# A change to a kernel

A Trainium2 kernel in raw Bass. Each change is traced through the code before it is run; then its result is given, and at the end why.

## The inputs

From the reference program:

~~~python
D_MODEL = 1024
BATCH = 1
SEQ = 512
DEPTH = 1
DEC_BATCH = 8
DEC_SEQ = 16
PAST_LEN = 512
CHUNK = 64
N_MEM = 256
EPS = 1e-6
GDN_HEADS = 4
GDN_DK = 128
GDN_DV = 128
GDN_CONV = 4
GDN_QK = GDN_HEADS * GDN_DK
GDN_V = GDN_HEADS * GDN_DV
GDN_CONV_DIM = 2 * GDN_QK + GDN_V
SC_DIM = 256
SC_GROUPS = 4
SC_CONV = 3
SB_HEADS = 4
SB_DH = 64
SB_W = SB_HEADS * SB_DH
SB_BLOCK = 128
D_MIX = GDN_V + SC_DIM + SB_W
IN_SIZES = (GDN_QK, GDN_QK, GDN_V, GDN_V, GDN_HEADS, GDN_HEADS,
            SC_DIM, SC_DIM, SC_DIM, SB_W, SB_W, SB_W)
D_IN = 2 * GDN_QK + 2 * GDN_V + 2 * GDN_HEADS + 3 * SC_DIM + 3 * SB_W
MEM_HEADS = 4
MEM_DH = 128
MEM_W = MEM_HEADS * MEM_DH
D_FF = 2816
FFN_CONV = 3
kernel_name = "hybrid_streaming_encoder_step"
F32 = jnp.float32
~~~

The reference program's inputs, by name, type and shape:

~~~text
x_prompt: float32 [1, 512, 1024]
x_sample: float32 [8, 16, 1024]
mem_prompt: float32 [1, 256, 1024]
state_gdn: float32 [1, 8, 4, 128, 128]
cache_gdn_conv: float32 [1, 8, 3, 1536]
cache_sc_conv: float32 [1, 8, 2, 256]
cache_sb_k: float32 [1, 8, 512, 4, 64]
cache_sb_v: float32 [1, 8, 512, 4, 64]
cache_mem_k: float32 [1, 8, 256, 4, 128]
cache_mem_v: float32 [1, 8, 256, 4, 128]
cache_ffn_conv: float32 [1, 8, 2, 2816]
norm_mix_g: float32 [1, 1024]
w_in: float32 [1, 1024, 3592]
gdn_conv_w: float32 [1, 4, 1536]
gdn_A_log: float32 [1, 4]
gdn_dt_bias: float32 [1, 4]
gdn_norm_g: float32 [1, 128]
sc_conv_w: float32 [1, 3, 256]
sc_norm_g: float32 [1, 256]
sb_norm_g: float32 [1, 256]
w_mix_out: float32 [1, 1024, 1024]
norm_mem_g: float32 [1, 1024]
mem_in_norm_g: float32 [1, 1024]
w_mq: float32 [1, 1024, 512]
w_mk: float32 [1, 1024, 512]
w_mv: float32 [1, 1024, 512]
mq_norm_g: float32 [1, 128]
mk_norm_g: float32 [1, 128]
w_mo: float32 [1, 512, 1024]
norm_ffn_g: float32 [1, 1024]
w_gate: float32 [1, 1024, 2816]
w_up: float32 [1, 1024, 2816]
ffn_conv_w: float32 [1, 3, 2816]
w_down: float32 [1, 2816, 1024]
~~~

## The kernel

This version passes the check below. Parts that the changes do not touch are left out, as marked.

~~~python
import concourse.bass as bass
from concourse import mybir
from contextlib import ExitStack
F32 = mybir.dt.float32
F32R = mybir.dt.float32r
ALU = mybir.AluOpType
ACT = mybir.ActivationFunctionType
AX = mybir.AxisListType
P = 128
D_MODEL, SEQ, DEC_BATCH, DEC_SEQ, PAST_LEN = 1024, 512, 8, 16, 512
KD = D_MODEL // P
TOK = SEQ + DEC_BATCH * DEC_SEQ
PT = SEQ // P
NT = TOK // P
# ... lines 15 to 18 left out
SC_DIM, SB_W, SB_DH = 256, 256, 64
D_IN = 3592
D_FF = 2816
FT = D_FF // P
GAB = 2048
SCOL = GAB + 2 * HEADS
CKCOL = SCOL + 3 * SC_DIM + SB_W
# ... lines 26 to 28 left out
BLK = 2048
# ... lines 30 to 35 left out
R2 = R1 + 2 * KD * TOK * 4
R3 = R2 + 6 * BLK * 4
R5 = R3 + FT * TOK * 4
def hybrid_step(nc, A, O):
    ctx = ExitStack()
    with ctx:
# ... lines 42 to 56 left out
        mhi = at("mhi", [P, KD, N_MEM], R0, F32R)
        mlo = at("mlo", [P, KD, N_MEM], R0 + KD * N_MEM * 4, F32R)
# ... lines 59 to 62 left out
        hhi = at("hhi", [P, KD, TOK], R1, F32R)
        hlo = at("hlo", [P, KD, TOK], R1 + KD * TOK * 4, F32R)
# ... lines 65 to 80 left out
        mxhi = at("mxhi", [P, KD, TOK], R3 + 4 * TOK * 4, F32R)
        mxlo = at("mxlo", [P, KD, TOK], R1, F32R)
# ... lines 83 to 87 left out
        wraw = [at(f"wraw{n}", [P, BLK], R2 + BLK * 4 * n) for n in range(2)]
        whi = [at(f"whi{n}", [P, BLK], R2 + BLK * 4 * (2 + n), F32R) for n in range(2)]
        wlo = [at(f"wlo{n}", [P, BLK], R2 + BLK * 4 * (4 + n), F32R) for n in range(2)]
# ... lines 91 to 111 left out
        act = at("act", [P, FT, TOK], R3)
# ... lines 113 to 133 left out
        w8raw = keep("w8raw", [P, KD, 8])
        w8hi = keep("w8hi", [P, KD, 8], F32R)
        w8lo = keep("w8lo", [P, KD, 8], F32R)
# ... lines 137 to 154 left out
        etotS = keep("etotS", [P, HEADS, DEC_BATCH])
        cacheT = keep("cacheT", [P, 12, 24])
        cacheS = keep("cacheS", [P, 2, 16])
        cst = keep("cst", [P, 12, 27])
        scst = keep("scst", [P, 2, 18])
        qbl = at("qbl", [P, 2, DEC_BATCH, 32], R0 + 15456)
        fcw = at("fcw", [P, FT, 3], R5)
        cacheF = at("cacheF", [P, FT, 16], R5 + 288)
        fcst = at("fcst", [P, FT, 18], R5 + 1696)
        strow = at("strow", [27, GDN_DIM], R1 + 24576)
        scsrow = at("scsrow", [18, SC_DIM], R1 + 24576 + 6144)
        frow = at("frow", [16, D_FF], R5 + 3296)
        fsrow = at("fsrow", [18, D_FF], R5 + 3296)
        assert at_r5[0] <= 229344, at_r5[0]
        assert R5 + 3296 + D_FF * 4 <= R5 + 15360
        bank = [ctx.enter_context(nc.psum_tensor(f"bank{b}", [P, 512], F32)) for b in range(8)]
        bank_full = [sem(f"bank_full{b}") for b in range(8)]
        bank_free = [sem(f"bank_free{b}") for b in range(8)]
# ... lines 173 to 179 stand in the diff
            "yhi_ready", "ylo_ready", "xres_loaded", "gm_loaded", "f_loaded", "qsq_ready", "qr_ready", "qm_ready",
            "max_ready", "prob_ready", *[f"mc_loaded{n}" for n in range(DEC_BATCH)], "om_hi", "ffn_conv", "ffn_silu", "ahi_ready",
            "alo_ready", "out_sb", "out_mk", "out_mv", "out_rows", "out_frows", "out_pstate", "out_sstate",
            "out_y", "dve_chain", "act_chain", "pool_chain")}
        def flat(t):
            return t[:, :, :].rearrange("p a b -> p (a b)")
        def quad(b):
            return bank[b][:, :].rearrange("p (a b) -> p a b", a=4)
        def conv_s(t):
            return t[:, PAD + SEQ:PAD + SEQ + DEC_BATCH * (PAD + DEC_SEQ)].rearrange("p (b t) -> p b t", b=DEC_BATCH)
        def tri(i):
            return uptri if i < PT else up16
        def mixed(f):
            return qkvz[:, f, :] if f < 4 else yb[:, f - 4, :] if f < 6 else yc[:, f - 6, :]
        def dest1(n, mem, x):
            return mem[:, :, n * P:(n + 1) * P] if n < 2 else x[:, :, (n - 2) * P:(n - 1) * P]
        def at_banks(n):
            return 1 if SB_ITEMS[n][0] == "p" else 2
        turns = [0] * 8
        use = {}
        ring_at = [0, 0]
        ksteps = [0]
        ends = {}
        def filled(eng, key):
            b, n = use[key]
            eng.wait_ge(bank_full[b], n)
            return b
# ... lines 207 to 212 stand in the diff
                filled(eng, what)
            else:
                eng.wait_ge(s["kstep"], what)
        blocks = []
        def cols(w, c0, n=256):
            blocks.append((w[:, c0:c0 + n].rearrange("(k p) c -> p k c", p=P), KD, n))
            return len(blocks) - 1
        def rows(w, k0, nk, c0):
            blocks.append((w[k0 * P:(k0 + nk) * P, c0:c0 + 512].rearrange("(k p) c -> p k c", p=P), nk, 512))
            return len(blocks) - 1
        B_MK = [rows(A["w_mk"], k, 4, 0) for k in (0, 4)]
        B_MV = [rows(A["w_mv"], k, 4, 0) for k in (0, 4)]
        B_CQ = cols(A["w_in"], SCOL + 3 * SC_DIM)
        B_CK = [rows(A["w_in"], k, 4, CKCOL) for k in (0, 4)]
        B_SB, B_SC, B_SX = [cols(A["w_in"], SCOL + SC_DIM * n) for n in range(3)]
        B_QKV = [cols(A["w_in"], 256 * n) for n in range(6)]
        B_Z = [cols(A["w_in"], 256 * n) for n in (6, 7)]
        B_OUT = [[rows(A["w_mix_out"], k, 4, 512 * h) for k in (4, 0)] for h in range(2)]
        B_MQ = [cols(A["w_mq"], 256 * n) for n in range(2)]
        B_MO = [[rows(A["w_mo"], 0, 4, 512 * h)] for h in range(2)]
        B_GU = [(cols(A["w_gate"], 256 * n), cols(A["w_up"], 256 * n)) for n in range(FT // 2)]
        B_DN = [[rows(A["w_down"], k, min(4, FT - k), 512 * h) for k in range(0, FT, 4)] for h in range(2)]
        NB = len(blocks)
        def wv(t, i):
            _, nk, n = blocks[i]
            return t[i % 2][:, 0:nk * n].rearrange("p (k c) -> p k c", k=nk)
# ... lines 239 to 254 left out
        WOVEN = [(name, i, c) for name, i in [("sC", B_SC), ("sx", B_SX)] + [(("qkv", n), b) for n, b in enumerate(B_QKV)]
# ... lines 256 to 259 left out
        @block.tensor
        def _(pe):
            T = nc.tensor
            def take(key, long=False):
                if long:
                    b = RING + ring_at[1] % 2
                    ring_at[1] += 1
                else:
                    b = ring_at[0] % RING
                    ring_at[0] += 1
                turns[b] += 1
                use[key] = (b, turns[b])
                if turns[b] > 1:
                    pe.wait_ge(bank_free[b], turns[b] - 1)
                return b
            def done(ins, key):
                ins.then_inc(bank_full[use[key][0]], 1)
            def step(ins, key):
                ins.then_inc(s["kstep"], 1)
# ... lines 279 to 285 stand in the diff
                    bs = [take(k) for k in keys]
                    for k in range(KD):
                        for w, parts in ((wh, (hi, lo)), (wl, (hi,))):
                            for h in range(2):
                                for a in parts:
                                    ins = T.matmul(bank[bs[h]][:, 0:HALF], w[:, k, c * P:(c + 1) * P],
                                                   a[:, k, h * HALF:(h + 1) * HALF],
                                                   start=(k == 0 and w is wh and a is hi),
                                                   stop=(k == KD - 1 and w is wl))
                                if k == KD - 1 and w is wl:
# ... lines 296 to 302 stand in the diff
                    b = take((name, c, h))
                    for k in range(KD):
                        cs = slice(c * P, (c + 1) * P)
                        o = bank[b][:, 0:HALF]
                        T.matmul(o, wh[:, k, cs], hhi[:, k, hs], start=(k == 0), stop=False)
                        T.matmul(o, wh[:, k, cs], hlo[:, k, hs], start=False, stop=False)
                        ins = T.matmul(o, wl[:, k, cs], hhi[:, k, hs], start=False, stop=(k == KD - 1))
                    done(ins, (name, c, h))
                if h == 1:
                    ends[i] = ("bank", (name, 1, 1))
            def down(name, half, blks, left, tiles, ready=None, behind=lambda i: None):
                keys = [(name, half, t) for t in range(tiles)]
                bs = [take(k) for k in keys]
# ... lines 316 to 322 stand in the diff
                            ready(half, k)
                        hi, lo = left(half, k)
                        for t in range(tiles):
                            o = bank[bs[t]][:, :]
                            T.matmul(o, hi[:, t * P:(t + 1) * P], wh[:, kk, :], start=(k == 0), stop=False)
                            T.matmul(o, hi[:, t * P:(t + 1) * P], wl[:, kk, :], start=False, stop=False)
                            ins = T.matmul(o, lo[:, t * P:(t + 1) * P], wh[:, kk, :], start=False, stop=(k == nk - 1))
                            if k == nk - 1:
                                done(ins, keys[t])
                        if k < nk - 1:
                            step(ins, (name, half, k))
                        else:
                            ends[(name, half, k)] = ("bank", keys[-1])
                        k += 1
                    ends[i] = ends[(name, half, k - 1)]
                    behind(i)
            def rows_tile(name, half, blks, left, t):
                b = take((name, half, t))
                k, tt = 0, slice(t * P, (t + 1) * P)
# ... lines 342 to 348 stand in the diff
                        T.matmul(bank[b][:, :], hi[:, tt], wh[:, kk, :], start=(k == 0), stop=False)
                        T.matmul(bank[b][:, :], hi[:, tt], wl[:, kk, :], start=False, stop=False)
                        ins = T.matmul(bank[b][:, :], lo[:, tt], wh[:, kk, :], start=False, stop=(k == nk - 1))
                        k += 1
                    if t == NT - 1 and k < nk:
                        step(ins, i)
                done(ins, (name, half, t))
                if t == NT - 1:
                    ends[blks[-1]] = ("bank", (name, half, t))
            def turn_rows(kind, n, src, ready):
                pe.wait_ge(s["xn_ready"], ready)
                for g in range(2):
                    b = take((kind, n, g))
                    for j in range(4):
                        ins = T.transpose(bank[b][:, j * P:(j + 1) * P], src[:, (4 * g + j) * P:(4 * g + j + 1) * P],
                                          ident[:, :])
                    done(ins, (kind, n, g))
            def scores(n):
                kind, x, i = SB_ITEMS[n]
# ... lines 368 to 481 left out
            pe.wait_ge(s["w8_ready"], 2)
            for h in range(2):
                b = take(("gates", h))
                hs = slice(h * HALF, (h + 1) * HALF)
                for k in range(KD):
                    T.matmul(bank[b][0:8, 0:HALF], w8hi[:, k, :], hhi[:, k, hs], start=(k == 0), stop=False)
                    T.matmul(bank[b][0:8, 0:HALF], w8hi[:, k, :], hlo[:, k, hs], start=False, stop=False)
                    ins = T.matmul(bank[b][0:8, 0:HALF], w8lo[:, k, :], hhi[:, k, hs], start=False, stop=(k == KD - 1))
                done(ins, ("gates", h))
            down("ck", 0, B_CK, lambda h, k: (hhi[:, k, :], hlo[:, k, :]), NT)
# ... lines 492 to 497 left out
            across("sB", B_SB, hhi, hlo)
# ... lines 499 to 519 left out
            def squares(c):
                pe.wait_ge(s["sq_ready"], c + 1)
# ... lines 522 to 525 left out
            for j in range(4):
                across(("z", j // 2), B_Z[j // 2], hhi, hlo, (j % 2,))
# ... lines 528 to 535 left out
            pe.wait_ge(s["conv_done"], 14)
# ... lines 537 to 721 left out
            down("out", 0, B_OUT[0], left_y, NT, ready_y)
            for n in range(NT):
                rows_tile("out", 1, B_OUT[1], left_y, n)
# ... lines 725 to 826 left out
            for bt in range(DEC_BATCH):
# ... lines 828 to 839 left out
                for half in range(2):
                    b2 = take(("mo", half, n)) if kk == 0 else use[("mo", half, n)][0]
                    wh, wl = wv(whi, B_MO[half][0]), wv(wlo, B_MO[half][0])
# ... lines 843 to 855 left out
            for j in range(FT):
                ins = T.transpose(bank[b][:, 16 * j:16 * j + 16], frow[:, j * P:(j + 1) * P], ident[0:16, 0:16])
# ... lines 858 to 861 left out
            across_half(("gate", 0), B_GU[0][0], 0)
            turn_norm3(4)
            across_half(("up", 0), B_GU[0][1], 0)
# ... lines 865 to 867 left out
            across_half(("gate", 0), B_GU[0][0], 1)
            across_half(("up", 0), B_GU[0][1], 1)
            for j in range(1, FT // 2):
                across(("gate", j), B_GU[j][0], hhi, hlo)
                across(("up", j), B_GU[j][1], hhi, hlo)
            def ready_a(h, k):
                pe.wait_ge(s["alo_ready"], FT * h + k + 1)
            def left_a(h, k):
                n = (FT * h + k) % KD
                return hhi[:, n, :], hlo[:, n, :]
            down("dn", 0, B_DN[0], left_a, NT, ready_a)
            pe.wait_ge(s["ffn_conv"], FT)
            for g in range(6):
                b = take(("frow", g))
                for j in range(4 * g, min(FT, 4 * g + 4)):
                    ins = T.transpose(bank[b][0:18, (j % 4) * P:(j % 4 + 1) * P], fcst[:, j, :], ident[:, :])
                done(ins, ("frow", g))
            down("dn", 1, B_DN[1], left_a, NT, ready_a)
        @block.sync
        def _(sp):
# ... lines 888 to 894 stand in the diff
                    sp.wait_ge(s["xn_ready"], n - XIN + 1)
                src = A["mem_prompt"][n * P:(n + 1) * P, :] if n < 2 else \
                    A["x_prompt"][(n - 2) * P:(n - 1) * P, :] if n < 2 + PT else A["x_sample"]
                D(xin[n % XIN][:, :], src).then_inc(s[f"x_loaded{n % XIN}"], 16)
            load_w(0)
            load_rows(0)
            D(gmin[:, :], A["mem_in_norm_g"].partition_broadcast(P)).then_inc(s["gmin_loaded"], 16)
            load_rows(1)
            load_rows(2)
            D(gmix[:, :], A["norm_mix_g"].partition_broadcast(P)).then_inc(s["gmix_loaded"], 16)
            load_w(1)
            load_rows(3)
            load_rows(4)
            load_w(2)
            for dst, src in small:
                D(dst, src).then_inc(s["small_loaded"], 16)
            load_rows(5)
            load_rows(6)
# ... lines 913 to 915 left out
            for i in range(3, B_OUT[0][0]):
                load_w(i)
                if i == B_CK[0]:
                    for t in range(2):
                        evacuated(sp, ("mk", 0, t))
                    D(O["p_mem_k"].rearrange("(t p) c -> p t c", p=P), mkout[:, :, :]).then_inc(s["out_mk"], 16)
                    for t in range(2):
                        evacuated(sp, ("mv", 0, t))
                    D(O["p_mem_v"].rearrange("(t p) c -> p t c", p=P), memv[:, :, :]).then_inc(s["out_mv"], 16)
                if i == B_QKV[1]:
                    for t in range(NT):
                        evacuated(sp, ("ck", 0, t))
                    for col, name in ((0, "sb_k"), (256, "sb_v")):
                        D(O["p_" + name].rearrange("(t p) c -> p t c", p=P), ckv[:, 0:PT, col:col + 256])\
                            .then_inc(s["out_sb"], 16)
                        D(O["s_" + name], ckv[:, PT, col:col + 256]).then_inc(s["out_sb"], 16)
            def load_k(bt):
                D(kraw[bt][:, :, :], A["cache_sb_k"][bt].rearrange("(j p) c -> p j c", p=P))\
                    .then_inc(s[f"kc_loaded{bt}"], 16)
            def load_v(bt):
# ... lines 936 to 942 stand in the diff
                    filled(sp, (("z", 1), c, h))
            for bt in range(4, DEC_BATCH):
                load_k(bt)
            load_v(0)
            load_v(1)
            for g in range(4):
                evacuated(sp, ("strow", g))
            D(O["p_gdn_conv"], strow[0:3, :]).then_inc(s["out_rows"], 16)
            D(O["s_gdn_conv"], strow[3:27, :]).then_inc(s["out_rows"], 16)
            D(O["p_sc_conv"], scsrow[0:2, :]).then_inc(s["out_rows"], 16)
            D(O["s_sc_conv"], scsrow[2:18, :]).then_inc(s["out_rows"], 16)
            sp.wait_ge(s["out_rows"], 64)
            load_v(2)
            load_v(3)
            for n in range(2):
                filled(sp, ("kc", 2 * n + 1, 1))
                load_w(B_OUT[0][n])
            for x in (0, 1):
                passed(sp, ("av", N_P + x))
                for b2 in range(2):
                    load_v(4 + 2 * x + b2)
            evacuated(sp, ("dX", LEVELS - 1, PT - 1))
            evacuated(sp, ("dX", SAMPLE_LEVELS - 1, PT))
            for bt in range(DEC_BATCH):
                D(stS[:, bt, :, :], A["state_gdn"][bt].rearrange("h k v -> k h v")).then_inc(s["st_loaded"], 16)
            for i in B_OUT[1]:
                load_w(i)
            evacuated(sp, ("dS", PT - 1))
            D(O["p_gdn_state"].rearrange("h k v -> k h v"), stP[(PT - 1) % 2][:, :, :]).then_inc(s["out_pstate"], 16)
            for h in range(HEADS):
                for g in range(2):
                    evacuated(sp, ("dSs", h, g))
            for bt in range(DEC_BATCH):
                D(O["s_gdn_state"][bt].rearrange("h k v -> k h v"), stS[:, bt, :, :]).then_inc(s["out_sstate"], 16)
            sp.wait_ge(s["ylo_ready"], 8)
# ... lines 978 to 980 left out
            D(frow[0:16, :], A["cache_ffn_conv"].rearrange("b t c -> (b t) c")).then_inc(s["f_loaded"], 16)
# ... lines 982 to 984 left out
            for i in range(B_OUT[1][1] + 1, B_GU[0][0]):
# ... lines 986 to 989 left out
            filled(sp, (("mq", 1), 1, 1))
            for bt in range(DEC_BATCH):
                load_mem(bt, "cache_mem_k")
            for bt in range(DEC_BATCH):
                filled(sp, ("km", bt, 1))
                load_mem(bt, "cache_mem_v")
            for i in range(B_GU[0][0], B_DN[1][0] + 2):
                load_w(i)
            for g in range(6):
                evacuated(sp, ("frow", g))
            D(O["p_ffn_conv"], fsrow[0:2, :]).then_inc(s["out_frows"], 16)
            D(O["s_ffn_conv"], fsrow[2:18, :]).then_inc(s["out_frows"], 16)
            for i in range(B_DN[1][0] + 2, NB):
                load_w(i)
            for half in range(2):
                for t in range(NT):
                    evacuated(sp, ("dn", half, t))
# ... lines 1007 to 1009 left out
            for name, n in (("out_sb", 4), ("out_mk", 1), ("out_mv", 1), ("out_rows", 4), ("out_frows", 2),
                            ("out_pstate", 1), ("out_sstate", DEC_BATCH), ("out_y", 2 * NT)):
                sp.wait_ge(s[name], 16 * n)
        @block.gpsimd
        def _(pool):
# ... lines 1015 to 1025 left out
            def cut_lo(i):
                pool.wait_ge(s["w_hi_ready"], i + 1)
                G.tensor_tensor(wv(wlo, i), wv(wraw, i), wv(whi, i).bitcast(F32), ALU.subtract)\
                    .then_inc(s["w_lo_ready"], 1)
            for i in range(4):
                cut_lo(i)
            pool.wait_ge(s["w8_ready"], 1)
            G.tensor_tensor(w8lo[:, :, :], w8raw[:, :, :], w8hi[:, :, :].bitcast(F32), ALU.subtract)\
                .then_inc(s["w8_ready"], 1)
            cut_lo(4)
            cut_lo(5)
# ... lines 1037 to 1053 left out
            link(sel(out=s64, in_=s64, compare_op=ALU.is_ge, fill=0.0, base=63, pattern=[[64, 2], [0, 64]],
                     channel_multiplier=-1))
            sel(out=own8[:, :], in_=own8[:, :], compare_op=ALU.is_ge, fill=0.0, base=DEC_SEQ - 1,
                pattern=[[DEC_SEQ, DEC_BATCH]], channel_multiplier=-1)
            G.tensor_copy(lmask[:, 0, :], ident[:, :])
            for l in range(1, LEVELS):
                m = 1 << l
                v = lmask[:, l, :].rearrange("p (a b) -> p a b", b=m)
                u = uptri[:, :].rearrange("p (a b) -> p a b", b=m)
                ins = sel(out=v, in_=u, compare_op=ALU.is_ge, fill=0.0, base=0, pattern=[[-m, P // m], [0, m]],
                          channel_multiplier=1)
            link(ins)
            link(G.tensor_copy(up16[:, :], lmask[:, 4, :]))
            for l in range(LEVELS):
                up = lmask[:, l + 1, :] if l < LEVELS - 1 else uptri[:, :]
                link(G.tensor_tensor(lmask[:, l, :], up, lmask[:, l, :], ALU.subtract))
            link(G.tensor_tensor(newi[:, 0:P], same16[:, :], up16[:, :], ALU.subtract))
            for q in range(1, 8):
                link(G.tensor_tensor(newi[:, 0:16], newi[:, 0:16], newi[:, 16 * q:16 * q + 16], ALU.add))
# ... lines 1073 to 1080 stand in the diff
                    pool.wait_ge(s["lt_ready"], i - 1)
                G.tensor_tensor(scr[8 + i % 2][:, :, :], scr[4 + i % 2][:, :, :],
                                spread(tri(i)[:, :], 1, [P, HEADS, P]), ALU.mult).then_inc(s["dtu_ready"], 1)
            decays(0)
            for i in range(NT):
                if i + 1 < NT:
                    decays(i + 1)
                evacuated(pool, ("brow", i))
                link(G.tensor_tensor(XT[:, i, :, :], LT[:, i, :, :], spread(lmask[:, 0, :], 1, [P, HEADS, P]), ALU.mult))
                G.tensor_tensor(XT[:, i, :, :], spread(ident[:, :], 1, [P, HEADS, P]), XT[:, i, :, :], ALU.subtract)\
                    .then_inc(s["xt0_ready"], 1)
            for n, (l, i) in enumerate(LM_ORDER):
                if n >= 2:
                    filled(pool, ("Y",) + LM_ORDER[n - 2])
                G.tensor_tensor(scr[4 + n % 2][:, :, :], LT[:, i, :, :], spread(lmask[:, l, :], 1, [P, HEADS, P]),
                                ALU.mult).then_inc(s["lm_ready"], 1)
            for i in B_OUT[0]:
                cut_lo(i)
            evacuated(pool, ("vn", PT))
            for h in range(HEADS):
                if h >= 2:
                    filled(pool, ("dSs", h - 2, 1))
                G.tensor_tensor(vmask[h % 2][:, :, :], spread(scr[8 + PT % 2][:, h, :], 1, [P, DEC_BATCH, P]),
                                spread(own8[:, :], 2, [P, DEC_BATCH, P]), ALU.mult).then_inc(s["vm_ready"], 1)
            for n, f in enumerate(GN):
                if n == 0:
                    filled(pool, ("o", PT))
# ... lines 1108 to 1114 stand in the diff
            V = nc.scalar.activation
            e = act_e
            chain = [0]
            def link(ins):
                chain[0] += 1
                ins.then_inc(s["act_chain"], 1)
                e.wait_ge(s["act_chain"], chain[0])
            def cut_hi(i):
                e.wait_ge(w_loaded[i % 2], 16 * (i // 2 + 1))
                if i >= 2:
                    passed(e, i - 2)
                V(wv(whi, i), wv(wraw, i), ACT.Copy).then_inc(s["w_hi_ready"], 1)
            def rstd(col, n=1, width=D_MODEL):
                link(V(stat[:, 1, col:col + n], stat[:, 0, col:col + n], ACT.Ln, bias=epsc[:, :], scale=1.0 / width))
                V(stat[:, 2, col:col + n], stat[:, 1, col:col + n], ACT.Exp, scale=-0.5).then_inc(s["rstd_ready"], 1)
            def hi_part(kind, n, dst):
                for g in range(2):
                    b = filled(e, (kind, n, g))
                    V(dst[:, 4 * g:4 * g + 4], quad(b), ACT.Copy).then_inc(s["h_hi_ready"], 1)
# ... lines 1134 to 1166 left out
            V(w8hi[:, :, :], w8raw[:, :, :], ACT.Copy).then_inc(s["w8_ready"], 1)
# ... lines 1168 to 1177 left out
            def gate(ct):
                e.wait_ge(s["conv_done"], ct + 3)
                V(cb[ct % 2][:, PAD:PAD + TOK], qkvz[:, ct, :], ACT.Sigmoid).then_inc(s["sig_ready"], 1)
# ... lines 1181 to 1192 left out
            def l2(c):
# ... lines 1194 to 1200 left out
                V(rA[c % 2][:, :], rA[c % 2][:, :], ACT.Exp, scale=-0.5).then_inc(s["rinv_ready"], 1)
# ... lines 1202 to 1237 left out
            cut_hi(B_CK[1])
            cut_hi(B_SB)
# ... lines 1240 to 1242 left out
            cut_hi(B_SC)
# ... lines 1244 to 1252 left out
            for n, (name, i, c) in enumerate(WOVEN):
# ... lines 1254 to 1260 left out
                elif name != "sx":
                    if ct < 2:
                        e.wait_ge(s["conv_done"], ct + 1)
                    else:
                        e.wait_ge(s["silu_done"], ct - 1)
# ... lines 1266 to 1268 left out
                if n == 9:
                    e.wait_ge(s["conv_done"], 2)
# ... lines 1271 to 1274 left out
            for j in range(4):
                if j == 0:
                    cut_hi(B_Z[1])
# ... lines 1278 to 1344 left out
            for l in range(1, LEVELS):
# ... lines 1346 to 1351 left out
                if l in (4, 5):
                    cut_hi(B_OUT[0][l - 4])
# ... lines 1354 to 1486 left out
            for j in range(FT // 2):
# ... lines 1488 to 1505 left out
            nxt = B_DN[0][0] + 2
            for n in range(2 * FT):
                half, k = divmod(n, FT)
                if n >= KD:
                    passed(e, ("dn",) + divmod(n - KD, FT))
                else:
                    filled(e, (("up", FT // 2 - 1), 1, 1))
                evacuated(e, (("up", k // 2), k % 2, 0))
                evacuated(e, (("up", k // 2), k % 2, 1))
                V(hhi[:, n % KD, :], act[:, k, :], ACT.Copy).then_inc(s["ahi_ready"], 1)
                if n % 4 == 3 and n >= KD and nxt < NB:
                    cut_hi(nxt)
                    nxt += 1
            while nxt < NB:
                cut_hi(nxt)
                nxt += 1
        @block.vector
        def _(dve):
            V = nc.vector
            chain = [0]
            def link(ins):
# ... lines 1527 to 1532 stand in the diff
                for g in range(2):
                    lo_part.count += 1
                    dve.wait_ge(s["h_hi_ready"], lo_part.count)
                    b, _ = use[(kind, n, g)]
                    V.tensor_tensor(lo[:, 4 * g:4 * g + 4], quad(b), hi[:, 4 * g:4 * g + 4].bitcast(F32), ALU.subtract)\
                        .then_inc(bank_free[b], 1)
            lo_part.count = 0
            def scaled1(n):
                dve.wait_ge(s["gmin_loaded" if n < 2 else "gmix_loaded"], 16)
                dve.wait_ge(s["rstd_ready"], n + 1 if n < 5 else n + 3)
                if n >= 2:
                    filled(dve, ("norm1", n - 2, 1))
                V.scalar_tensor_tensor(out=xn[n % 2][:, :], in0=xin[n % XIN][:, :], scalar=stat[:, 2, n:n + 1],
                                       in1=(gmin if n < 2 else gmix)[:, :], op0=ALU.mult, op1=ALU.mult)\
                    .then_inc(s["xn_ready"], 1)
            def lo1(n):
                lo_part("norm1", n, dest1(n, mhi, hhi), dest1(n, mlo, hlo))
            scaled1(0)
# ... lines 1551 to 1556 left out
            scaled1(4)
            dve.wait_ge(s["small_loaded"], 16 * SMALL_LOADS)
            for t in range(2):
                dve.wait_ge(s["rstd_ready"], 6 + t)
                b = filled(dve, ("mk", 0, t))
                for h in range(HEADS):
                    ins = V.scalar_tensor_tensor(out=mkout[:, t, h * P:(h + 1) * P], in0=bank[b][:, h * P:(h + 1) * P],
                                                 scalar=stat[:, 2, 17 + 4 * t + h:18 + 4 * t + h], in1=gmk[:, :],
                                                 op0=ALU.mult, op1=ALU.mult)
                ins.then_inc(bank_free[b], 1)
            lo1(3)
            scaled1(5)
            lo1(4)
            scaled1(6)
            lo1(5)
            lo1(6)
            b = filled(dve, ("cache", 0))
            V.tensor_copy(flat(cacheT), bank[b][:, 0:288])
            V.tensor_copy(flat(cacheS), bank[b][:, 288:320]).then_inc(bank_free[b], 1)
# ... lines 1576 to 1581 stand in the diff
                V.memset(t[:, 640:641], 1.0)
            for c in range(2):
                for h in range(2):
                    evacuated(dve, (("cq", 0), c, h))
            for h2 in range(2):
                r = slice(64 * h2, 64 * h2 + 64)
# ... lines 1588 to 1593 stand in the diff
                first = PAD + 1 - taps
                ts, os = conv_s(t), out[:, SEQ:TOK].rearrange("p (b t) -> p b t", b=DEC_BATCH)
                keep_n = taps - 1
                V.tensor_copy(state[:, 0:keep_n], t[:, PAD + SEQ - keep_n:PAD + SEQ])
                V.tensor_copy(state[:, keep_n:].rearrange("p (b t) -> p b t", b=DEC_BATCH),
                              ts[:, :, PAD + DEC_SEQ - keep_n:])
                for k in range(taps):
                    a, bb = t[:, first + k:first + k + SEQ], ts[:, :, first + k:first + k + DEC_SEQ]
                    if k == 0:
                        V.tensor_scalar(out[:, 0:SEQ], a, w[:, 0:1], None, ALU.mult)
                        ins = V.tensor_scalar(os, bb, w[:, 0:1], None, ALU.mult)
                    else:
                        V.scalar_tensor_tensor(out=out[:, 0:SEQ], in0=a, scalar=w[:, k:k + 1], in1=out[:, 0:SEQ],
                                               op0=ALU.mult, op1=ALU.add)
                        ins = V.scalar_tensor_tensor(out=os, in0=bb, scalar=w[:, k:k + 1], in1=os,
                                                     op0=ALU.mult, op1=ALU.add)
                    if k < taps - 1:
                        link(ins)
                return ins
            def pads(t, cache, n):
                link(V.tensor_copy(conv_s(t)[:, :, PAD - n:PAD], cache.rearrange("p (b t) -> p b t", b=DEC_BATCH)))
            def gdn_conv(ct):
                t = cb[ct % 2]
                if ct >= 2:
                    dve.wait_ge(s["silu_done"], ct - 1)
# ... lines 1619 to 1621 left out
                conv(t, qkvz[:, ct, :], gcw[:, ct, :], 4, cst[:, ct, :], 3).then_inc(s["conv_done"], 1)
            def silu(ct):
                dve.wait_ge(s["sig_ready"], ct + 1)
                V.tensor_tensor(qkvz[:, ct, :], qkvz[:, ct, :], cb[ct % 2][:, PAD:PAD + TOK], ALU.mult)\
                    .then_inc(s["silu_done"], 1)
            def square(c):
                if c < 2:
                    passed(dve, ("av", N_P - 1))
                    dve.wait_ge(s["silu_done"], c + 1)
                if c >= 2:
                    filled(dve, ("l2", c - 2, 1))
                V.tensor_tensor(sqA[c % 2][:, :], qkvz[:, c, :], qkvz[:, c, :], ALU.mult).then_inc(s["sq_ready"], 1)
            def unit(c):
                dve.wait_ge(s["rinv_ready"], c + 1)
                V.scalar_tensor_tensor(out=qkvz[:, c, :], in0=qkvz[:, c, :], scalar=DK ** -0.5 if c < 4 else 1.0,
                                       in1=rA[c % 2][:, :], op0=ALU.mult, op1=ALU.mult).then_inc(s["l2_done"], 1)
            def short_conv(c):
# ... lines 1639 to 1655 left out
                V.tensor_tensor(yb[:, c, :], yb[:, c, :], scC[:, c, :], ALU.mult).then_inc(s["conv_done"], 1)
# ... lines 1657 to 1667 left out
                link(V.tensor_tensor_scan(mr, mr, ones[:, 0:1].to_broadcast([P, w]), 1.0, ALU.mult, ALU.mult))
                V.tensor_tensor(a[:, 640 - w:640], a[:, 640 - w:640], m[:, 641 - w:641], ALU.mult)\
                    .then_inc(s["A_ready"], 1)
            def strow_part():
                for g in range(3):
                    b = filled(dve, ("strow", g))
                    V.tensor_copy(strow[:, g * 512:(g + 1) * 512], bank[b][0:27, :]).then_inc(bank_free[b], 1)
                b = filled(dve, ("strow", 3))
                V.tensor_copy(scsrow[:, :], bank[b][0:18, 0:SC_DIM]).then_inc(bank_free[b], 1)
            def beta_decay():
                evacuated(dve, ("gates", 2))
                V.tensor_tensor(gtmp[:, 3], gba[:, :, 4:8], spread(dtb[:, :], 1, [P, NT, HEADS]), ALU.add)\
                    .then_inc(s["gates_act"], 1)
                dve.wait_ge(s["gates_act"], 2)
                link(V.tensor_scalar(gtmp[:, 0], gtmp[:, 0], 1.0, None, ALU.add))
                V.reciprocal(beta[:, :, :], gtmp[:, 0])
                link(V.tensor_scalar(gtmp[:, 2], gtmp[:, 3], 0.0, None, ALU.max))
                link(V.tensor_tensor(gtmp[:, 2], gtmp[:, 2], gtmp[:, 1], ALU.add))
# ... lines 1686 to 1700 stand in the diff
            for c in range(8):
                unit(c)
                if c + 2 < 8:
                    square(c + 2)
                if c == 1:
                    beta_decay()
                if c == 3:
                    strow_part()
            dve.wait_ge(s["l2_done"], 8)
            for t in att_m:
                ins = V.memset(t[:, 640:641], 1.0)
            link(ins)
            for n in range(N_P, NI):
                weights(n)
            passed(dve, ("av", NI - 1))
            def decay_part(i):
                b = filled(dve, ("gcol", i))
                V.tensor_copy(gcs[:, i, 0:2, :].rearrange("p a h -> p (a h)"), bank[b][:, 0:8]).then_inc(bank_free[b], 1)
                evacuated(dve, ("gcol", i))
                V.tensor_tensor(gcs[:, i, 2, :], gcs[:, i, 1, :], gcs[:, i, 0, :], ALU.subtract).then_inc(s["dif_ready"], 1)
# ... lines 1721 to 1723 left out
                for h in range(HEADS):
                    ins = V.tensor_scalar(scr[4 + i % 2][:, h, :], bank[b][:, h * P:(h + 1) * P], gcs[:, i, 0, h:h + 1], 0.0,
                                          ALU.subtract, ALU.min)
# ... lines 1727 to 1762 left out
            for l in range(1, LEVELS):
# ... lines 1764 to 1766 left out
                for i in TILES_AT[l]:
                    b = filled(dve, ("dX", l, i))
                    V.tensor_tensor(XT[:, i, :, :], XT[:, i, :, :], quad(b), ALU.subtract).then_inc(bank_free[b], 1)
# ... lines 1770 to 1821 left out
            def add_res(name, half, t):
                b = filled(dve, (name, half, t))
                c = slice(512 * half, 512 * half + 512)
                V.tensor_tensor(xres[:, t, c], xres[:, t, c], bank[b][:, :], ALU.add).then_inc(bank_free[b], 1)
# ... lines 1826 to 1836 left out
            for n in range(NT):
                add_res("out", 0, n)
            dve.wait_ge(s["gm_loaded"], 16)
            for n in range(NT):
                add_res("out", 1, n)
# ... lines 1842 to 1874 left out
            def om_part(i):
# ... lines 1876 to 1878 left out
                V.tensor_tensor(omlo[:, :, c], quad(b), omhi[:, :, c].bitcast(F32), ALU.subtract).then_inc(bank_free[b], 1)
# ... lines 1880 to 1902 left out
            def add_mem(n):
                add_res("mo", 0, n)
                add_res("mo", 1, n)
# ... lines 1906 to 1916 left out
            scaled_rows("norm3", 3, 12, gffn, xn3)
            norm_lo("norm3", 2)
            add_mem(4)
            dve.wait_ge(s["f_loaded"], 64)
            b = filled(dve, ("cacheF", 0))
            V.tensor_copy(flat(cacheF), bank[b][:, 0:16 * FT]).then_inc(bank_free[b], 1)
            evacuated(dve, ("cacheF", 0))
            scaled_rows("norm3", 4, 12, gffn, xn3)
            for t in cb:
                ins = V.memset(t[:, 0:PAD], 0.0)
            link(ins)
            norm_lo("norm3", 3)
            norm_lo("norm3", 4)
            for j in range(FT // 2):
                for c in range(2):
                    ct = 2 * j + c
                    t = cb[ct % 2]
                    pads(t, cacheF[:, ct, :], 2)
# ... lines 1935 to 1940 stand in the diff
                    for h in range(2):
# ... lines 1942 to 1962 stand in the diff
        "cache_mem_k", "cache_mem_v", "cache_ffn_conv", "norm_mix_g", "w_in", "gdn_conv_w", "gdn_A_log", "gdn_dt_bias",
        "gdn_norm_g", "sc_conv_w", "sc_norm_g", "sb_norm_g", "w_mix_out", "norm_mem_g", "mem_in_norm_g", "w_mq", "w_mk",
        "w_mv", "mq_norm_g", "mk_norm_g", "w_mo", "norm_ffn_g", "w_gate", "w_up", "ffn_conv_w", "w_down"]
_SHAPES = {"x_prompt": (512, 1024), "x_sample": (128, 1024), "mem_prompt": (256, 1024), "state_gdn": (8, 4, 128, 128),
           "cache_gdn_conv": (8, 3, 1536), "cache_sc_conv": (8, 2, 256), "cache_sb_k": (8, 512, 256),
           "cache_sb_v": (8, 512, 256), "cache_mem_k": (8, 256, 512), "cache_mem_v": (8, 256, 512),
           "cache_ffn_conv": (8, 2, 2816)}
_OUTS = [("y_prompt", (512, 1024), (1, 512, 1024)), ("y_sample", (128, 1024), (8, 16, 1024)),
         ("p_gdn_state", (4, 128, 128), (1, 1, 4, 128, 128)), ("p_gdn_conv", (3, 1536), (1, 1, 3, 1536)),
         ("p_sc_conv", (2, 256), (1, 1, 2, 256)), ("p_sb_k", (512, 256), (1, 1, 512, 4, 64)),
         ("p_sb_v", (512, 256), (1, 1, 512, 4, 64)), ("p_mem_k", (256, 512), (1, 1, 256, 4, 128)),
         ("p_mem_v", (256, 512), (1, 1, 256, 4, 128)), ("p_ffn_conv", (2, 2816), (1, 1, 2, 2816)),
         ("s_gdn_state", (8, 4, 128, 128), (1, 8, 4, 128, 128)), ("s_gdn_conv", (24, 1536), (1, 8, 3, 1536)),
         ("s_sc_conv", (16, 256), (1, 8, 2, 256)), ("s_sb_k", (128, 256), (1, 8, 16, 4, 64)),
         ("s_sb_v", (128, 256), (1, 8, 16, 4, 64)), ("s_ffn_conv", (16, 2816), (1, 8, 2, 2816))]
def kernel(**inputs):
    import numpy as _np
    import concourse.bacc as _bacc
# ... lines 1981 to 1983 left out
    for name in _INS:
# ... lines 1985 to 1987 left out
        A[name] = nc.dram_tensor(f"in_{name}", a.shape, F32, kind="ExternalInput").ap()
# ... lines 1989 to 1993 left out
~~~

## The check

Each version is built for the chip and then run in the instruction-level simulator with its race detector on. The run must end, and the outputs must be finite and agree with the reference within bounds. A version can fail by a data race, a semaphore race, a deadlock, NaN or inf, wrong values, a read of memory that it has not written, or a refusal by the build. The simulator fills memory that was never written with NaN and refuses most reads of bytes that still belong to an earlier tile.

## Change 1, to the kernel above

~~~diff
--- before.py
+++ after.py
@@ -173,7 +173,7 @@
         w_loaded = [sem(f"w_loaded{n}") for n in range(2)]
         s = {n: sem(n) for n in (
             "eps_ready", "ident_ready", "consts", "small_loaded", "gmin_loaded", "gmix_loaded", *[f"x_loaded{n}" for n in range(XIN)], "rstd_ready", "xn_ready", "h_hi_ready",
-            "w_hi_ready", "w_lo_ready", "w8_ready", "kstep", "conv_done", "sig_ready", "silu_done", "sq_ready", "rinv_ready",
+            "w_hi_ready", "w_lo_ready", "w_lo_dve", "w8_ready", "kstep", "conv_done", "sig_ready", "silu_done", "sq_ready", "rinv_ready",
             "l2_done", "gates", "gates_act", "rhs_ready", "dif_ready", "dt_ready", "dtu_ready", "small_exp",
             "lt_ready", "xt0_ready", "lm_ready", "kd_ready", "vc_loaded0", "vc_loaded1", "vc_loaded2", "vc_loaded3",
             *[f"kc_loaded{n}" for n in range(DEC_BATCH)], "A_ready", "q_blocks", "st_loaded", "vm_ready", "sqf_ready", "rf_ready", "y_ready",
@@ -207,6 +207,11 @@
         def evacuated(eng, key):
             b, n = use[key]
             eng.wait_ge(bank_free[b], n)
+        def on_dve(i):
+            return B_CK[1] <= i < B_OUT[0][0] or i >= B_GU[1][0]
+        def lo_cut(eng, i):
+            mine = sum(on_dve(j) == on_dve(i) for j in range(i + 1))
+            eng.wait_ge(s["w_lo_dve" if on_dve(i) else "w_lo_ready"], mine)
         def passed(eng, key):
             kind, what = ends[key]
             if kind == "bank":
@@ -279,7 +284,7 @@
                 ksteps[0] += 1
                 ends[key] = ("k", ksteps[0])
             def across(name, i, hi, lo, cs=(0, 1)):
-                pe.wait_ge(s["w_lo_ready"], i + 1)
+                lo_cut(pe, i)
                 wh, wl = wv(whi, i), wv(wlo, i)
                 for c in cs:
                     keys = [(name, c, h) for h in range(2)]
@@ -296,7 +301,7 @@
                                     done(ins, keys[h])
                 ends[i] = ("bank", keys[1])
             def across_half(name, i, h):
-                pe.wait_ge(s["w_lo_ready"], i + 1)
+                lo_cut(pe, i)
                 wh, wl = wv(whi, i), wv(wlo, i)
                 hs = slice(h * HALF, (h + 1) * HALF)
                 for c in range(2):
@@ -316,7 +321,7 @@
                 nk = sum(blocks[i][1] for i in blks)
                 k = 0
                 for i in blks:
-                    pe.wait_ge(s["w_lo_ready"], i + 1)
+                    lo_cut(pe, i)
                     wh, wl = wv(whi, i), wv(wlo, i)
                     for kk in range(blocks[i][1]):
                         if ready:
@@ -342,7 +347,7 @@
                 nk = sum(blocks[i][1] for i in blks)
                 for i in blks:
                     if t == 0:
-                        pe.wait_ge(s["w_lo_ready"], i + 1)
+                        lo_cut(pe, i)
                     wh, wl = wv(whi, i), wv(wlo, i)
                     for kk in range(blocks[i][1]):
                         hi, lo = left(half, k)
@@ -888,7 +893,7 @@
             D = sp.dma_start
             def load_w(i):
                 if i >= 2:
-                    sp.wait_ge(s["w_lo_ready"], i - 1)
+                    lo_cut(sp, i - 2)
                 D(wv(wraw, i), blocks[i][0]).then_inc(w_loaded[i % 2], 16)
             def load_rows(n):
                 if n >= XIN:
@@ -936,7 +941,7 @@
                 D(vraw[bt % 4][:, :, :], A["cache_sb_v"][bt].rearrange("(j p) c -> p j c", p=P))\
                     .then_inc(s[f"vc_loaded{bt % 4}"], 16)
             for bt in range(4):
-                sp.wait_ge(s["w_lo_ready"], B_Z[bt // 2] + 1)
+                lo_cut(sp, B_Z[bt // 2])
                 load_k(bt)
             for c in range(2):
                 for h in range(2):
@@ -1073,8 +1078,6 @@
             link(G.tensor_copy(newm[0:64, 96:112], newi[0:64, 0:16]))
             link(G.tensor_copy(newm[64:P, 112:128], newi[64:P, 0:16]))
             G.tensor_scalar(newi[:, :], newm[:, :], -1.0, 1.0, ALU.mult, ALU.add).then_inc(s["consts"], 1)
-            for i in range(6, B_OUT[0][0]):
-                cut_lo(i)
             def decays(i):
                 pool.wait_ge(s["dt_ready"], i + 1)
                 if i >= 2:
@@ -1108,7 +1111,7 @@
                 pool.wait_ge(s["yhi_ready"], n + 1)
                 G.tensor_tensor(mxlo[:, f, :], mixed(f), mxhi[:, f, :].bitcast(F32), ALU.subtract)\
                     .then_inc(s["ylo_ready"], 1)
-            for i in range(B_OUT[0][1] + 1, NB):
+            for i in range(B_OUT[1][0], B_GU[0][0]):
                 cut_lo(i)
         @block.scalar
         def _(act_e):
@@ -1527,6 +1530,10 @@
                 chain[0] += 1
                 ins.then_inc(s["dve_chain"], 1)
                 dve.wait_ge(s["dve_chain"], chain[0])
+            def cut_lo(i):
+                dve.wait_ge(s["w_hi_ready"], i + 1)
+                V.tensor_tensor(wv(wlo, i), wv(wraw, i), wv(whi, i).bitcast(F32), ALU.subtract)\
+                    .then_inc(s["w_lo_dve"], 1)
             for t in cb:
                 V.memset(t[:, 0:PAD], 0.0)
             def lo_part(kind, n, hi, lo):
@@ -1576,6 +1583,7 @@
             for h in range(2):
                 b = filled(dve, ("gates", h))
                 V.tensor_copy(gT[:, h * HALF:(h + 1) * HALF], bank[b][0:8, 0:HALF]).then_inc(bank_free[b], 1)
+            cut_lo(B_CK[1])
             filled(dve, ("mv", 0, 1))
             link(V.memset(qbl[:, :, :, :], 0.0))
             for t in att_m:
@@ -1588,6 +1596,7 @@
                 ins = V.tensor_copy(qbl[r, :, :, 16 * h2:16 * h2 + 16],
                                     cq[r, :, SEQ:TOK].rearrange("p a (b t) -> p a b t", b=DEC_BATCH))
             ins.then_inc(s["q_blocks"], 1)
+            cut_lo(B_SB)
             b = filled(dve, ("gates", 2))
             V.tensor_copy(flat(gba), bank[b][:, 0:8 * NT]).then_inc(bank_free[b], 1)
             def conv(t, out, w, taps, state, npads):
@@ -1686,15 +1695,19 @@
                 V.scalar_tensor_tensor(out=gdec[:, :, :], in0=gtmp[:, 2], scalar=-1.0,
                                        in1=spread(nA[:, :], 1, [P, NT, HEADS]), op0=ALU.mult, op1=ALU.mult)\
                     .then_inc(s["gates"], 1)
+            cut_lo(B_SC)
             for n, (name, i, c) in enumerate(WOVEN):
                 ct = n - 4
                 if name == "sx":
                     short_conv(c)
                 elif ct >= 0:
                     gdn_conv(ct)
+                if c == 0:
+                    cut_lo(i + 1)
                 weights(n)
                 if ct >= 1:
                     silu(ct - 1)
+            cut_lo(B_Z[1])
             silu(11)
             square(0)
             square(1)
@@ -1935,6 +1948,7 @@
                     for h in range(2):
                         evacuated(dve, (("gate", j), c, h))
                     conv(t, act[:, ct, :], fcw[:, ct, :], 3, fcst[:, ct, :], 2).then_inc(s["ffn_conv"], 1)
+                cut_lo(28 + 2 * j)
                 for c in range(2):
                     ct = 2 * j + c
                     dve.wait_ge(s["ffn_silu"], ct + 1)
@@ -1942,21 +1956,27 @@
                         b = filled(dve, (("up", j), c, h))
                         hs = slice(h * HALF, (h + 1) * HALF)
                         V.tensor_tensor(act[:, ct, hs], act[:, ct, hs], bank[b][:, 0:HALF], ALU.mult).then_inc(bank_free[b], 1)
+                cut_lo(29 + 2 * j)
             def act_lo(n):
                 half, k = divmod(n, FT)
                 dve.wait_ge(s["ahi_ready"], n + 1)
                 V.tensor_tensor(hlo[:, n % KD, :], act[:, k, :], hhi[:, n % KD, :].bitcast(F32), ALU.subtract)\
                     .then_inc(s["alo_ready"], 1)
-            for n in range(FT + 4):
+            nxt = B_DN[0][0] + 2
+            for n in range(2 * FT):
+                if n == FT + 6:
+                    for t in range(NT):
+                        add_res("dn", 0, t)
+                    for g in range(6):
+                        b = filled(dve, ("frow", g))
+                        w = min(4, FT - 4 * g) * P
+                        V.tensor_copy(fsrow[:, 512 * g:512 * g + w], bank[b][0:18, 0:w]).then_inc(bank_free[b], 1)
                 act_lo(n)
-            for n in range(NT):
-                add_res("dn", 0, n)
-            for g in range(6):
-                b = filled(dve, ("frow", g))
-                w = min(4, FT - 4 * g) * P
-                V.tensor_copy(fsrow[:, 512 * g:512 * g + w], bank[b][0:18, 0:w]).then_inc(bank_free[b], 1)
-            for n in range(FT + 4, 2 * FT):
-                act_lo(n)
+                if n % 4 == 3 and n >= KD:
+                    cut_lo(nxt)
+                    nxt += 1
+            for i in range(nxt, NB):
+                cut_lo(i)
             for n in range(NT):
                 add_res("dn", 1, n)
 _INS = ["x_prompt", "x_sample", "mem_prompt", "state_gdn", "cache_gdn_conv", "cache_sc_conv", "cache_sb_k", "cache_sb_v",
~~~

### Trace

1. The hunks in order.
   - A semaphore `w_lo_dve` is added.
   - `on_dve` and `lo_cut` are added. Each weight block belongs to GpSimd or the Vector engine, and waits count the blocks of that owner up to `i`.
   - Four PE waits (`across`, `across_half`, `down`, `rows_tile`) change from `w_lo_ready >= i + 1` to `lo_cut(pe, i)`.
   - Sync's `load_w` and its `B_Z` wait become `lo_cut`.
   - GpSimd loses `for i in range(6, B_OUT[0][0])`. Its last loop becomes `range(B_OUT[1][0], B_GU[0][0])` instead of `range(B_OUT[0][1] + 1, NB)`.
   - The Vector engine gains its own `cut_lo`, with calls for `B_CK[1]`, `B_SB`, `B_SC`, `i + 1` in the WOVEN loop, `B_Z[1]`, `28 + 2 * j`, `29 + 2 * j`, then `nxt` up to `NB`.
   - The last `act_lo` loops are merged, with `add_res("dn", 0, t)` and the `frow` copies at `n == FT + 6`.
   - Buffers touched: `wraw`, `whi`, `wlo`, `fsrow`, `xres`, `hlo`.

2. Block numbers, from the order of the `blocks.append` calls: B_MK 0, 1; B_MV 2, 3; B_CQ 4; B_CK 5, 6; B_SB 7, B_SC 8, B_SX 9; B_QKV 10 to 15; B_Z 16, 17; B_OUT [18, 19] and [20, 21]; B_MQ 22, 23; B_MO 24 and 25. B_GU has FT // 2 = 11 pairs, (26, 27), (28, 29), up to (46, 47). B_DN has 6 blocks per half, 48 to 53 and 54 to 59. NB = 60. The literal 28 thus equals `B_GU[1][0]`.

3. Owners by `on_dve`: the test is `6 <= i < 18 or i >= 28`. The Vector engine owns 6 to 17 and 28 to 59, which is 44 blocks. GpSimd owns 0 to 5 and 18 to 27, which is 16 blocks.

4. Vector cuts actually issued: 6, 7, 8. In WOVEN, each `c == 0` trip cuts `i + 1`: block 8 gives 9, block 9 gives 10, a middle trip at block 12 gives 13, and block 15 gives 16. Then 17. The FFN loop runs j = 0 to 10, giving 28 and 29 first, 38 and 39 at j = 5, 48 and 49 last. In the `act_lo` loop `nxt` starts at 48 + 2 = 50, and `n % 4 == 3 and n >= KD` holds for n = 11, 15, ..., 43, nine cuts, 50 to 58. The tail cuts 59. The set is exactly 6 to 17 and 28 to 59, in rising order, so the Vector side's counts agree with `mine`.

5. GpSimd cuts actually issued: `for i in range(4)`, then 4 and 5, make six. `for i in B_OUT[0]` adds 18 and 19. The new last loop is `range(20, 26)`, adding 20 to 25. That is 6 + 2 + 6 = 14 increments of `w_lo_ready`, against 16 owned blocks. Blocks 26 and 27 have no cut in this list.

6. Could an unseen line cut 26 and 27? The omitted lines are unchanged by the diff. In the passing version GpSimd's printed calls were 0 to 5, 6 to 17, 18 and 19, and 20 to 59, exactly one for every block, and its consumers waited for `w_lo_ready >= i + 1`. A further omitted increment would have let such a wait pass a block early. The Vector engine's `cut_lo` is new, so no omitted old line calls it. Its calls in the diff start at 28 in the FFN. The suspicion stands.

7. Follow the wait. PE reaches `across_half(("gate", 0), B_GU[0][0], 0)`, which calls `lo_cut(pe, 26)`. `on_dve(26)` is false, and `mine` counts 0 to 5 and 18 to 26, giving 6 + 9 = 15. PE waits for `w_lo_ready >= 15`, while the count stops at 14. Nothing else increments that semaphore, so PE never issues the gate matmuls.

8. The others then stop too. Sync at `load_w(28)` runs `lo_cut(sp, 26)`, again 15. The Vector engine's first FFN trip waits in `evacuated(dve, (("gate", 0), c, h))` for banks that PE never fills. The `mo` blocks 24 and 25 still complete: `lo_cut` on 25 wants 14, which arrives.

9. Does something earlier fail first? Blocks 6 to 17 now sit in the Vector queue, so an earlier cycle is possible. `cut_lo(6)` needs `w_hi_ready >= 7`, and ACT's `cut_hi(6)` needs block 6 loaded and PE past block 4. It comes after the `gates` copies, whose matmuls precede `down("ck", ...)` on PE, so PE is not waiting for 6 at that point. `cut_lo(7)` needs PE past block 5, which ends at a step inside ck. `cut_lo(i + 1)` in WOVEN needs PE past block i - 1, an earlier item. Block 17 needs PE past 15, and ACT cuts it at j == 0. The interleaving on omitted ACT and PE lines cannot be checked fully, but a cycle there would be a hang as well.

10. Races in the moved cuts. Is `wlo[i % 2]` rewritten while PE reads block i - 2? Vector's `cut_lo` waits for `w_hi_ready >= i + 1`, and ACT increments that only after `passed(e, i - 2)` says PE finished. Is `wraw` reloaded too soon? `lo_cut(sp, i - 2)` waits on the owner's own count, and each owner cuts in rising order. The two semaphores have one incrementing engine each, so no wait can be met by a stranger's increment. The hand-over from Vector block 16 to GpSimd block 18 goes through the same ACT wait. These close.

11. Legality of the new operands: `wlo`, `wraw` and `whi` are SBUF tiles over all partitions with equal dtype views, so the two SBUF inputs start in the same quadrant. The Trainium skill's Vector page warns of hangs only for differing quadrants. That is clean. The reordered `dn` tail at n = 28 has FT + 6 act parts ready, but it lies beyond the stopped point.

12. Weighing: blocks 26 and 27 lost their cut when GpSimd's last range was shortened to end at `B_GU[0][0]`, while the Vector calls begin at `B_GU[1][0]`. The wait for 15 against a total of 14 holds on every schedule. Nothing earlier was found in the printed lines. The forecast is that the run stalls at the first gate matmul and ends as a deadlock.

Verdict before the run: it deadlocks (chance of passing: 3 in 100).

### Result

The version deadlocked.

~~~text
DeadlockException: Deadlock detected!
simulate(): machine quiescent with 16 timeline(s) still parked — deadlock:
  Core 0: SP is stuck at I-7661 (DMACopy, kernel.py:897
~~~

## Trying a fix

Steps 5, 7 and 8 found it: 14 increments against 15. Line 897 of `kernel.py` is the DMA in `load_w`, where SP's I-7661 is parked, likely for block 28. The message, cut there, names none of its other 15 timelines. GpSimd must cut 26 and 27.

~~~diff
--- before.py
+++ after.py
@@ -1112,5 +1112,5 @@
                 G.tensor_tensor(mxlo[:, f, :], mixed(f), mxhi[:, f, :].bitcast(F32), ALU.subtract)\
                     .then_inc(s["ylo_ready"], 1)
-            for i in range(B_OUT[1][0], B_GU[0][0]):
+            for i in range(B_OUT[1][0], B_GU[1][0]):
                 cut_lo(i)
         @block.scalar
~~~

GpSimd's last loop becomes 20 to 27, so `w_lo_ready` ends at 16, the number of blocks it owns, and the Vector engine takes over at 28. The waits for 15 and 16 are met. Blocks 28 and 29 follow through the usual ACT and PE waits, and no memory is added. The remaining risk is an omitted wait that still holds an old count, or a hidden cycle in the Vector queue; the printed tail counts close. Chance of passing: 88 in 100.

The patched version passed the check.

The pass confirms that all of `lo_cut`'s waits can be met once GpSimd cuts 20 to 27; it does not show which block I-7661 was to load (the patched version was not run on a chip). The patch cures the fault. It gives up nothing of the change: the Vector engine keeps its 44 blocks.

## Why change 1 failed

The deciding rule is arithmetic in the code: a wait may not ask for more increments than are issued. Before the change GpSimd cut every block and each wait asked for `i + 1`, so no second list of owners could disagree with its loops. A chip would hang as well, since the Trainium skill's page on debugging hangs names unsatisfiable semaphore waits as a usual cause; not run there.

The trace in hindsight. The forecast was right. Step 5 decided it, and step 7 turned its count into a wait that cannot be met. Step 8 also placed Sync's stall at `load_w(28)`, which agrees with the stuck DMACopy. The recounts of steps 3 and 4 hold.

Three details are off, and none changes the verdict. Step 8 places the Vector engine's stall in the first FFN trip, but on PE `turn_norm3(4)` stands after the blocked `across_half(("gate", 0), B_GU[0][0], 0)`, and the Vector engine calls `norm_lo("norm3", 4)` before its FFN loop, so it likely stops there already; the body of `norm_lo` is not printed. Step 11's equal dtype views hold for the two inputs only, since `wlo` is declared F32R and written without a bitcast. Its "only for differing quadrants" is too narrow as well: the same page also warns that high-rate semaphore increments from one engine can deadlock another on trn2.

Step 6 rested on left-out GpSimd lines, argued from the old `i + 1` waits. Step 9 left the interleaving on omitted ACT and PE lines open. The patched version passes after changing only the range end, which settles both for the simulator: no hidden cut covered 26 and 27, and no earlier cycle stops the run.

To carry over. When work on numbered blocks is split between engines with a semaphore each, list the blocks each engine really processes and compare them with the ownership test used in the waits, above all where one loop's end and another's start are written separately.
